# A change to a kernel

A Trainium2 kernel in raw Bass. Each change is traced through the code before it is run; then its result is given, and at the end why.

## The inputs

From the reference program:

~~~python
D_MODEL = 2048
BATCH = 1
SEQ = 512
DEPTH = 1
DEC_BATCH = 8
DEC_SEQ = 16
PAST_LEN = 128
CHUNK = 64
HEAD_DIM = 64
A_HEADS = 16
A_PREV_CHUNKS = 8
A_REL_CLIP = 128
B_Q_HEADS = 16
B_KV_HEADS = 2
B_WINDOW = 128
B_PREV_CHUNKS = B_WINDOW // CHUNK
A_WIDTH = A_HEADS * HEAD_DIM
B_WIDTH = B_Q_HEADS * HEAD_DIM
B_KV_WIDTH = B_KV_HEADS * HEAD_DIM
IN_SPLITS = (A_WIDTH, A_WIDTH, A_WIDTH, B_WIDTH, B_KV_WIDTH, B_KV_WIDTH, D_MODEL, D_MODEL)
IN_COLS = sum(IN_SPLITS)
PEER_HEADS = 8
PEER_KEYS = 128
PEER_EXPERTS = PEER_KEYS * PEER_KEYS
PEER_QDIM = 256
PEER_TOPK = 16
PEER_BLOCK = 128
LN_EPS = 1e-5
DEEPNORM_ALPHA = (2 * DEPTH) ** 0.25
DEEPNORM_BETA = (8 * DEPTH) ** -0.25
kernel_name = "hybrid_chunk_band_attn_peer_streaming_step"
_drawn_inputs = setup_inputs
def setup_inputs(seed: int = 0) -> dict:
    key = jax.random.key(seed)
    ks = jax.random.split(key, 24)
    f32 = jnp.float32
    nrm = lambda k, shape: jax.random.normal(k, shape, dtype=f32)
    la = min(A_PREV_CHUNKS * CHUNK, PAST_LEN)
    lb = min(B_WINDOW, PAST_LEN)
    col_scale = np.ones((IN_COLS,), dtype=np.float32)
    offs = np.cumsum((0,) + IN_SPLITS)
    col_scale[offs[2]:offs[3]] = DEEPNORM_BETA
    col_scale[offs[5]:offs[6]] = DEEPNORM_BETA
    w_in = nrm(ks[4], (D_MODEL, IN_COLS)) * (D_MODEL ** -0.5) * jnp.asarray(col_scale)
    return {
        "x_prompt": nrm(ks[0], (BATCH, SEQ, D_MODEL)),
        "x_sample": nrm(ks[1], (DEC_BATCH, DEC_SEQ, D_MODEL)),
        "cache_a_k": nrm(ks[2], (DEC_BATCH, la, A_HEADS, HEAD_DIM)),
        "cache_a_v": nrm(ks[3], (DEC_BATCH, la, A_HEADS, HEAD_DIM)) * DEEPNORM_BETA,
        "cache_b_k": nrm(ks[5], (DEC_BATCH, lb, B_KV_HEADS, HEAD_DIM)),
        "cache_b_v": nrm(ks[6], (DEC_BATCH, lb, B_KV_HEADS, HEAD_DIM)) * DEEPNORM_BETA,
        "w_in": w_in,
        "rel_bias_table": 0.5 * nrm(ks[7], (A_HEADS, 2 * A_REL_CLIP + 1)),
        "b_sinks": nrm(ks[8], (B_Q_HEADS,)),
        "w_proj_a": nrm(ks[9], (A_WIDTH, D_MODEL)) * (A_WIDTH ** -0.5) * DEEPNORM_BETA,
        "w_proj_b": nrm(ks[10], (B_WIDTH, D_MODEL)) * (B_WIDTH ** -0.5) * DEEPNORM_BETA,
        "w_out": nrm(ks[11], (D_MODEL, D_MODEL)) * (D_MODEL ** -0.5) * DEEPNORM_BETA,
        "ln1_g": 1.0 + 0.05 * nrm(ks[12], (D_MODEL,)),
        "ln1_b": 0.02 * nrm(ks[13], (D_MODEL,)),
        "peer_w_query": nrm(ks[14], (D_MODEL, PEER_HEADS * PEER_QDIM)) * (D_MODEL ** -0.5),
        "peer_sub_keys_1": nrm(ks[15], (PEER_KEYS, PEER_QDIM // 2)) * ((PEER_QDIM // 2) ** -0.5),
        "peer_sub_keys_2": nrm(ks[16], (PEER_KEYS, PEER_QDIM // 2)) * ((PEER_QDIM // 2) ** -0.5),
        "peer_u": nrm(ks[17], (PEER_EXPERTS, D_MODEL)) * (D_MODEL ** -0.5),
        "peer_v": nrm(ks[18], (PEER_EXPERTS, D_MODEL)) * DEEPNORM_BETA,
        "ln2_g": 1.0 + 0.05 * nrm(ks[19], (D_MODEL,)),
        "ln2_b": 0.02 * nrm(ks[20], (D_MODEL,)),
    }
def setup_inputs(seed=0):
    import zlib
    import numpy as np
    out = dict(_drawn_inputs(seed))
    spreads = {}
    factors = {'rel_bias_table': 2.809, 'b_sinks': 4.613, 'ln2_b': 2.874}
    for name, (base, spread) in spreads.items():
        noise = np.random.default_rng([zlib.crc32(name.encode()), seed]).standard_normal(out[name].shape)
        drawn = base * np.exp(spread * noise) if base else spread * noise
        out[name] = __import__('jax').numpy.asarray(drawn.astype(out[name].dtype))
    for name, factor in factors.items():
        out[name] = (out[name] * factor).astype(out[name].dtype)
    return out
~~~

## The kernel

This version passes the check below. Parts that the changes do not touch are left out, as marked.

~~~python
from contextlib import ExitStack
import numpy as np
import concourse.bass as bass
from concourse import mybir
P = 128
D = 2048
KT_N = D // P
SEQ, DEC_B, DEC_T = 512, 8, 16
T = SEQ + DEC_B * DEC_T
HALF = T // 2
NB = T // P
PAST = 128
HD = 64
PAIRS = 8
PH, TOPK, KEYS = 8, 16, 128
EPS = 1e-5
ALPHA = float(2.0 ** 0.25)
SCALE = HD ** -0.5
# ... lines 19 to 26 stand in the diff
U_PROJ = U_GATE + N_GATE
U_OUT = U_PROJ + N_PROJ
U_QUERY = U_OUT + N_OUT
U_PEER = U_QUERY + N_QUERY
UNITS = U_PEER + 2 * EG * GROUPS
ROW_KB, ROW_QA, ROW_QB = 16, 18, 26
class Own:
    def __init__(self, eng, sem, apart):
        self.eng, self.sem, self.apart, self.n, self.off = eng, sem, apart, 0, 0
    def done(self, ins):
        ins.then_inc(self.sem, 1)
        self.n += 1
    def wait(self):
        self.eng.wait_ge(self.sem, self.off + self.n)
    def wait_apart(self):
        self.wait()
        self.eng.sem_inc(self.apart, 1)
    def enter(self, i, per):
        self.start, self.per = self.n, per
        self.off = i * per
# ... lines 47 to 53 stand in the diff
    ds = bass.ds
    with ExitStack() as ctx:
        def dram(name, shape):
            return nc.dram_tensor(name, shape, f32).ap()
        def sb(name, shape, dt=f32):
            return ctx.enter_context(nc.sbuf_tensor(name, shape, dt))
        def sem(name):
            return ctx.enter_context(nc.semaphore(name))
        g_s = dram("gate_scratch", (N_GATE, P, T))
        y_s = dram("attn_scratch", (KT_N, P, T))
# ... lines 64 to 69 stand in the diff
        w_lo = [sb(f"w_lo{s}", [P, D], f32r) for s in range(2)]
# ... lines 71 to 79 stand in the diff
        lnt = sb("lnt", [P, 4 * KT_N])
        small = sb("small", [P, 16])
        ident, ones, iota, bmask = (cst[:, P * i:P * i + P] for i in range(4))
        Rt = R[:, :].rearrange("p (k t) -> p k t", k=KT_N)
# ... lines 84 to 99 left out
        den = [small[:, 10 + s:11 + s] for s in range(2)]
        ev = [W2[:, T * s:T * s + T] for s in range(2)]
        gate_t = [W2[:, 2 * T * (s + 1):2 * T * (s + 2)] for s in range(2)]
# ... lines 103 to 113 stand in the diff
        cand, cand2 = area(3200, 1280), area(4480, 1280)
        val = area(5760, 160).rearrange("p (b s k) -> p b s k", b=NB, s=2)
        idx_f = area(5920, 160).rearrange("p (b s k) -> p b s k", b=NB, s=2)
        pick_g = area(6080, T).rearrange("p (b k) -> p b k", b=NB)
        c_f = [area(6720, 80), area(6800, 80)]
        eq = area(6880, 1280)
        pick_e = [area(8160, T).rearrange("p (b k) -> p b k", b=NB), area(8800, T).rearrange("p (b k) -> p b k", b=NB)]
        idx_u = area(9440, 160).bitcast(u32).rearrange("p (b s k) -> p b s k", b=NB, s=2)
        ci_u = area(9600, 80).bitcast(u32)
        cp_u = [area(9680, 80).bitcast(u32), area(9760, 80).bitcast(u32)]
        psum_g = area(9840, 40)
        top_v = area(9880, 80)
        g_buf = [area(w * GT * KEYS, GT * KEYS).rearrange("p (e t) -> p e t", t=GT) for w in range(2)]
# ... lines 127 to 136 stand in the diff
        hi_done, split_done, unit_done = sem("hi_done"), sem("split_done"), sem("unit_done")
        mv_in = [sem(f"mv_in{q}") for q in range(4)]
        mvh_done, mv_ready = sem("mvh_done"), sem("mv_ready")
        const_in, tab_done = sem("const_in"), sem("tab_done")
        qkv_evac, gate_evac = sem("qkv_evac"), sem("gate_evac")
        qkv_stored = [sem(f"qkv_stored{s}") for s in range(2)]
        gate_stored = [sem(f"gate_stored{s}") for s in range(2)]
        att_in, s_full, s_taken, nmax_ready, e_ready, p_ready = (
            sem(n) for n in ("att_in", "s_full", "s_taken", "nmax_ready", "e_ready", "p_ready"))
        t_full, t_taken, o_full, o_taken, y_stored = (
            sem(n) for n in ("t_full", "t_taken", "o_full", "o_taken", "y_stored"))
        gate_in = [sem(f"gate_in{s}") for s in range(2)]
        sig_done, za_done, z_taken, msum_done = (sem(n) for n in ("sig_done", "za_done", "z_taken", "msum_done"))
        m_stored = [sem(f"m_stored{s}") for s in range(2)]
        x_in = [sem(f"x_in{s}") for s in range(2)]
        r_done = sem("r_done")
        ln = [{n: sem(f"ln{p}_{n}") for n in ("sum", "centered", "squared", "sq_used", "var", "std", "scaled", "out")}
              for p in range(2)]
        y_out_done = sem("y_out_done")
        res_done = sem("res_done")
        q_evac, sc_full, sc_taken, topk_done = (sem(n) for n in ("q_evac", "sc_full", "sc_taken", "topk_done"))
# ... lines 158 to 163 stand in the diff
        dve_own = sem("dve_own")
        dve_apart, pool_apart = sem("dve_apart"), sem("pool_apart")
        STEPS = [(hh, i) for hh in range(2) for i in range(4)] + [(0, "sample"), (1, "sample")]
# ... lines 167 to 182 left out
        def _(sp):
            for s in range(2):
                sp.dma_start(raw[s][:, :], wstream[s]).then_inc(raw_full[s], 16)
            with sp.Fori(1, UNITS // 2) as i:
                for s in range(2):
                    sp.wait_ge(split_done, 2 * i + s - 1)
# ... lines 189 to 191 left out
        def _(pool):
            def split(s, pair):
                pool.wait_ge(raw_full[s], 16 * pair + 16)
                pool.sem_inc(pool_apart, 1)
                pool.tensor_scalar(w_hi[s][:, :], raw[s][:, :], 1.0, 0.0, ALU.mult, ALU.add).then_inc(hi_done, 1)
# ... lines 197 to 208 stand in the diff
                if phase is not None and k % 4 == 0:
                    pe.wait_ge(mv_ready, KT_N * phase + k + 4)
                for n, (a, b) in enumerate(((w_hi, mv_hi), (w_hi, mv_lo), (w_lo, mv_hi))):
# ... lines 212 to 215 left out
            def unit(s, n, free, phase):
                pe.wait_ge(split_done, n + 1)
                pe.wait_ge(*free)
                for k in range(KT_N):
                    last = k_step(s, k, s, 0, KT_N - 1, phase)
                last.then_inc(unit_done, 1)
# ... lines 222 to 224 left out
            def scores(mix, j, t):
                hh, i = STEPS[t]
                rows = slice(HD * hh, HD * hh + HD)
                bank = s_bank[t % 2]
# ... lines 229 to 246 left out
            def cached_scores(mix, j, hh):
                rows = slice(HD * hh, HD * hh + HD)
# ... lines 249 to 318 left out
            with pe.Fori(0, N_PROJ // 2) as i:
                for s in range(2):
                    m = 2 * i + s
                    pe.wait_ge(split_done, U_PROJ + m + 1)
                    for z in range(2):
                        pe.wait_ge(z_taken, 2 * m + z + 1)
                        for k in range(8 * z, 8 * z + 8):
                            last = k_step(s, k, z, 8 * z, 8 * z + 7, 1)
                        last.then_inc((za_done, unit_done)[z], 1)
# ... lines 328 to 347 stand in the diff
                four, one = sc_parts(s)
                for b in range(NB):
                    out = four[:, P * b:P * b + P] if b < 4 else one
                    last = pe.matmul(out, qe[s][:, P * b:P * b + P], subkt[:, KEYS * s:KEYS * s + KEYS],
                                     start=True, stop=True)
                last.then_inc(sc_full, 1)
            with pe.Fori(0, N_QUERY // 2) as i:
                unit(0, U_QUERY + 2 * i, (q_evac, 2 * i + 1), 3)
                pe.wait_ge(split_done, U_QUERY + 2 * i + 2)
                pe.wait_ge(q_evac, 2 * i + 2)
                for k in range(KT_N):
                    last = k_step(1, k, 1, 0, KT_N - 1, 3)
                    if k == 3:
# ... lines 361 to 410 stand in the diff
            act.dma_start(subkt[:, :], subk).then_inc(const_in, 16)
            act.dma_start(sinkt[:, :], sinks).then_inc(const_in, 16)
            act.dma_start(lnt[:, :], lnp).then_inc(const_in, 16)
            def load_moving(src, phase, after):
# ... lines 415 to 447 left out
            def take(mix, j, what):
                kind, t = what
                if kind == "v":
                    src, dst = (t_bank[:, 0:512], vn[:, 0:512]) if t == 0 else (t_bank[:, 0:P], vn[:, 512:T])
                elif kind == "c":
                    src, dst = t_bank[:, 0:P], st_sb[t][:, :]
                else:
                    w = width(mix, STEPS[t][1])
                    src, dst = t_bank[:, 0:w], pt_sb[t % 2][:, 0:w]
# ... lines 457 to 508 left out
            for n in range(2):
                act.wait_ge(t_full, T_BASE["b"] - 1 + n)
                src, dst = (t_bank[:, 0:512], vn[:, 0:512]) if n == 0 else (t_bank[:, 0:P], vn[:, 512:T])
# ... lines 512 to 517 left out
            with act.Fori(0, N_PROJ // 2) as i:
                for s in range(2):
# ... lines 520 to 526 left out
                    act.dma_start(m_s[ds(m, 1)].rearrange("a p t -> p (a t)"), ev[s]).then_inc(m_stored[s], 16)
            load_moving(m_s, 2, ((m_stored[0], 16 * (N_PROJ // 2)), (m_stored[1], 16 * (N_PROJ // 2)), (unit_done, U_OUT)))
            with act.Fori(0, N_OUT // 2) as i:
                for s in range(2):
                    act.wait_ge(r_done, 2 * i + s + 1)
                    act.dma_start(x_res[s], x_t[ds(2 * i + s, 1)].rearrange("a p t -> p (a t)")).then_inc(x_in[s], 16)
            def layer_norm(q, finish):
                for k in range(KT_N):
# ... lines 535 to 547 stand in the diff
            layer_norm(0, lambda k: act.activation(mv_hi[:, k, :], Rt[:, k, :], ACT.Copy).then_inc(mvh_done, 1))
            act.wait_ge(mv_ready, 4 * KT_N)
            act.sem_inc(q_evac, 2)
            act.sem_inc(sc_taken, 2)
            with act.Fori(0, N_QUERY // 2) as i:
                for s in range(2):
                    c = 2 * i + s
                    act.wait_ge(unit_done, U_QUERY + c + 1)
                    act.activation(two(qe[s]), acc(s), ACT.Copy).then_inc(q_evac, 1)
                    act.wait_ge(sc_full, c + 1)
                    act.wait_ge(topk_done, c + 1)
# ... lines 559 to 599 stand in the diff
            def split_low(phase):
                for k in range(KT_N):
                    dve.wait_ge(mvh_done, KT_N * phase + k + 1)
                    dve.tensor_tensor(mv_lo[:, k, :], Rt[:, k, :], mv_hi[:, k, :].bitcast(f32), ALU.subtract) \
# ... lines 604 to 606 left out
            def soft_in(mix, j, t):
                hh, i = STEPS[t]
                w, step = width(mix, i), STEP_BASE[mix] + NS * j + t
                buf, bank = s_sb[t % 2], s_bank[t % 2]
# ... lines 611 to 634 left out
            def soft_out(mix, j, t):
                w = width(mix, STEPS[t][1])
                dve.wait_ge(e_ready, STEP_BASE[mix] + NS * j + t + 1)
                total = rsum[t % 2]
                if mix == "b":
                    own.done(dve.tensor_tensor(den[t % 2], rsum[t % 2], esink[t % 2], ALU.add))
                    own.wait()
                    total = den[t % 2]
# ... lines 643 to 646 left out
            def out_take(mix, j, t, pair):
                hh, i = STEPS[t]
                rows, at = slice(HD * hh, HD * hh + HD), SEQ if i == "sample" else P * i
# ... lines 650 to 669 left out
            with dve.Fori(0, N_PROJ // 2) as i:
                for s in range(2):
# ... lines 672 to 680 left out
                    dve.tensor_tensor(ev[s], ga, gb, ALU.add).then_inc(msum_done, 1)
            split_low(2)
            dve.sem_inc(r_done, 2)
            with dve.Fori(0, N_OUT // 2) as i:
                for s in range(2):
                    m = 2 * i + s
                    dve.wait_ge(x_in[s], 16 * i + 16)
                    dve.wait_ge(unit_done, U_OUT + m + 1)
# ... lines 689 to 707 stand in the diff
                for b in range(NB):
                    last = dve.max(out_v(b)[:, 0:8], src(b))
                own.done(last)
# ... lines 711 to 761 left out
            own.wait()
            gm = cand[:, 0:NB * PH]
            own.done(dve.tensor_copy(gm.unsqueeze(2), g3[:, :, 0:1]))
            own.wait()
            wide = [P, NB * PH, TOPK]
            dve.tensor_tensor(g3, g3, gm.unsqueeze(2).to_broadcast(wide), ALU.subtract).then_inc(gexp_in, 1)
            dve.wait_ge(gexp_done, 1)
            own.done(dve.tensor_reduce(psum_g, g3, AX.X, ALU.add))
            own.wait()
# ... lines 771 to 780 stand in the diff
                        dve.tensor_scalar(oh2[:, n, :], iota, pick_t[2][:, tok], None, ALU.is_equal)
                        last = dve.tensor_scalar(oh1[:, n, :], iota, pick_t[1][:, tok], pick_t[0][:, tok],
                                                 ALU.is_equal, ALU.mult)
# ... lines 784 to 818 stand in the diff
    import concourse.bacc as _bacc
    from concourse import mybir as _mybir
    from concourse.bass_utils import run_bass_kernel_spmd as _run
# ... lines 822 to 824 left out
    x_t = np.ascontiguousarray(x.T).reshape(KT_N, P, T)
    order = np.array([h for j in range(PAIRS) for h in (j, PAIRS + j)])
    def units(w):
        rows, cols = w.shape
# ... lines 829 to 834 left out
    ws = np.empty((UNITS, P, D), f)
    ws[U_QKV:U_GATE] = np.concatenate([units(w) for w in (ka, va, kb, vb, qa, qb)], 0)
    ws[U_GATE:U_PROJ:2] = units(ga)
    ws[U_GATE + 1:U_PROJ:2] = units(gb)
# ... lines 839 to 847 stand in the diff
    cvb = a["cache_b_v"].reshape(DEC_B, PAST, 2 * HD).transpose(1, 0, 2).reshape(P, DEC_B * P)
    rext = np.pad(a["rel_bias_table"], ((0, 0), (0, 383)), mode="edge")[:, ::-1]
    negs = np.full((16, 64, 64), NEG, f)
# ... lines 851 to 853 left out
    bp_b = np.where((seen >= 0) & (seen <= 2), -slope[:, None, None] * np.abs(q + P - c).astype(f), f(NEG)).astype(f)
    bs_b = (-slope[:, None, None] * np.abs(q % DEC_T + PAST - np.arange(144)[None]).astype(f)).astype(f)
    bmask = np.where(q // DEC_T == np.arange(P)[None] // DEC_T, f(0), f(NEG))
    consts = np.concatenate([np.eye(P), np.ones((P, P)), np.tile(np.arange(P), (P, 1)), bmask], 1).astype(f)
    sinks = np.tile(a["b_sinks"][order][None], (P, 1))
    lnp = np.concatenate([a[n].reshape(KT_N, P).T for n in ("ln1_g", "ln1_b", "ln2_g", "ln2_b")], 1)
# ... lines 860 to 866 stand in the diff
        args.append(nc.dram_tensor("in_" + name, arr.shape, _mybir.dt.from_np(arr.dtype), kind="ExternalInput").ap())
    args.append(nc.dram_tensor("out_p", (N_QKV, P, T), _mybir.dt.float32, kind="ExternalOutput").ap())
    args.append(nc.dram_tensor("out_y", (KT_N, P, T), _mybir.dt.float32, kind="ExternalOutput").ap())
    build(nc, *args)
# ... lines 871 to 881 left out
~~~

## The check

Each version is built for the chip and then run in the instruction-level simulator with its race detector on. The run must end, and the outputs must be finite and agree with the reference within bounds. A version can fail by a data race, a semaphore race, a deadlock, NaN or inf, wrong values, a read of memory that it has not written, or a refusal by the build. The simulator fills memory that was never written with NaN and refuses most reads of bytes that still belong to an earlier tile. The race detector takes semaphore waits and drains, with what follows from them, as order. Queue order serves between TensorE's matmuls and transposes, except in the row-tile case below; on another engine it does not order a compute instruction's write after an earlier compute instruction's read, whatever the distance. It also counts as data races, when nothing orders them, two engines on one PSUM bank and 32-partition quadrant, reads included; two matmuls from different row tiles of one tiling mode into one bank and quadrant; and two Pool instructions in which different Q7 cores both read or both write the same 16 partitions, the cores being counted from each operand's start partition. A wait on an engine's compute instruction covers its earlier compute instructions. Most reads of SBUF or PSUM bytes last written under another tensor's name are refused, padding included.

## Change 1, to the kernel above

~~~diff
--- before.py
+++ after.py
@@ -19,8 +19,13 @@
 NEG = -1e30
 EG = 4
 GROUPS = KEYS // EG
-GT = 40
-GBLK = T // GT
+GT = 32
+GBLK = SEQ // GT
+TAIL = 4
+EARLY = 5
+N_EARLY = EG * EARLY
+PICKS = PH * TOPK
+STEPS_G = 2 * PICKS // GROUPS
 N_QKV, N_GATE, N_PROJ, N_OUT, N_QUERY = 34, 32, 16, 16, 16
 U_QKV = 0
 U_GATE = U_QKV + N_QKV
@@ -47,7 +52,7 @@
     def leave(self, trips):
         assert self.n - self.start == self.per, (self.n - self.start, self.per)
         self.n, self.off = self.start + self.per * trips, 0
-def build(nc, x_t, wstream, cka, cva, ckb, cvb, rext, negs, bp_b, bs_b, sinks, lnp, subk, consts, pt_out, y_out):
+def build(nc, x_t, wstream, u_rows, v_rows, cka, cva, ckb, cvb, rext, negs, bp_b, bs_b, sinks, lnp, subk, consts, pt_out, y_out):
     f32, f32r, u32 = mybir.dt.float32, mybir.dt.float32r, mybir.dt.uint32
     ALU, ACT = mybir.AluOpType, mybir.ActivationFunctionType
     AX = mybir.AxisListType
@@ -64,6 +69,7 @@
         m_s = dram("merge_scratch", (KT_N, P, T))
         bp_a = dram("bias_prompt_a", (16, P, 512))
         bs_a = dram("bias_sample_a", (16, P, 144))
+        a_s = dram("early_act", (N_EARLY, P, SEQ))
         G_s = dram("gate_matrix", (GBLK, P, KEYS, GT))
         raw = [sb(f"w_raw{s}", [P, D]) for s in range(2)]
         w_hi = [sb(f"w_hi{s}", [P, D], f32r) for s in range(2)]
@@ -71,9 +77,10 @@
         mv_hi = sb("mv_hi", [P, KT_N, T], f32r)
         mv_lo = sb("mv_lo", [P, KT_N, T], f32r)
         R = sb("work", [P, KT_N * T])
-        ww_hi = sb("ww_hi", [P, EG, T], f32r)
-        ww_lo = sb("ww_lo", [P, EG, T], f32r)
-        W2 = sb("work2", [P, 6 * T])
+        ww_hi = sb("ww_hi", [P, EG, SEQ], f32r)
+        ww_lo = sb("ww_lo", [P, EG, SEQ], f32r)
+        W2 = sb("work2", [P, 5120])
+        idx8 = sb("idx8", [P, STEPS_G], u32)
         cst = sb("cst", [P, 4 * P])
         subkt = sb("subkt", [P, 2 * KEYS])
         sinkt = sb("sinkt", [P, 16])
@@ -103,11 +110,16 @@
         x_res = [W2[:, 2 * T + T * s:3 * T + T * s] for s in range(2)]
         mean_t, rstd_t = W2[:, 0:T], W2[:, T:2 * T]
         sq_t = x_res
-        pick_t = [W2[:, T * q:T * q + T] for q in range(3)]
-        oh1 = W2[:, 3 * T:3 * T + 8 * P].rearrange("p (n e) -> p n e", n=8)
+        act_t = [W2[:, SEQ * s:SEQ * s + SEQ] for s in range(2)]
+        pick_t = [W2[:, SEQ * (q + 2):SEQ * (q + 3)] for q in range(3)]
+        oh1 = W2[:, 5 * SEQ:5 * SEQ + 8 * P].rearrange("p (n e) -> p n e", n=8)
         oh2 = ww_hi[:, :, :].rearrange("p e t -> p (e t)")[:, 0:8 * P].rearrange("p (n e) -> p n e", n=8)
-        act_t = ev
-        G4 = W2[:, 2 * T:6 * T].rearrange("p (b e t) -> p b e t", b=GBLK, e=EG)
+        G4 = W2[:, 2 * SEQ:6 * SEQ].rearrange("p (b e t) -> p b e t", b=GBLK, e=EG)
+        r_acc = R[:, 0:KT_N * SEQ].rearrange("p (k t) -> p k t", k=KT_N)
+        r_smp = R[:, KT_N * SEQ:KT_N * T].rearrange("p (k t) -> p k t", k=KT_N)
+        rows_t = [W2[:, 6 * SEQ:10 * SEQ], R[:, KT_N * SEQ:KT_N * T]]
+        gate_n, idx_n, act_n = cst[:, 3 * P:4 * P], subkt[:, 0:P].bitcast(u32), subkt[:, P:2 * P]
+        dots = sb("dots", [P, STEPS_G])
         qe = [area(0, T), area(T, T)]
         sc_sb = [area(1280, T), area(1920, T)]
         sc2 = area(2560, T)
@@ -127,10 +139,15 @@
         banks = ctx.enter_context(nc.psum_tensor("banks", [P, 8, 512], f32))
         def acc(s):
             return banks[:, 2 * s:2 * s + 2, 0:HALF]
+        nat = banks[:, 4:8, :].rearrange("p b c -> p (b c)")
         def two(ap):
             return ap.rearrange("p (a t) -> p a t", a=2)
         s_bank = [banks[:, 4, :], banks[:, 5, :]]
         t_bank, o_bank = banks[:, 6, :], banks[:, 7, :]
+        ln_parts = [[(lambda k, h=h: Rt[:, k, HALF * h:HALF * h + HALF], slice(HALF * h, HALF * h + HALF),
+                      lambda z, h=h: acc(z)[:, h, :]) for h in range(2)],
+                    [(lambda k: r_acc[:, k, :], slice(0, SEQ), lambda z: banks[:, 2 * z, 0:SEQ]),
+                     (lambda k: r_smp[:, k, :], slice(SEQ, T), lambda z: banks[:, 2 * z + 1, 0:T - SEQ])]]
         def sc_parts(s):
             return banks[:, 4 + 2 * s, :], banks[:, 5 + 2 * s, 0:P]
         raw_full = [sem(f"raw_full{s}") for s in range(2)]
@@ -158,6 +175,12 @@
         gexp_in, gexp_done, picks_done, picks_full, picks_taken = (
             sem(n) for n in ("gexp_in", "gexp_done", "picks_done", "picks_full", "picks_taken"))
         oh_ready, g_full, g_evac = sem("oh_ready"), sem("g_full"), sem("g_evac")
+        act_stored = [sem(f"act_stored{s}") for s in range(2)]
+        act_in = [sem(f"act_in{s}") for s in range(2)]
+        rows_in = [sem(f"rows_in{s}") for s in range(2)]
+        idx_ready, idx8_ready, rows_used, nat_ready, act_n_ready, act_n_gelu, nat_out, nat_t, smp_ready = (
+            sem(n) for n in ("idx_ready", "idx8_ready", "rows_used", "nat_ready", "act_n_ready", "act_n_gelu",
+                             "nat_out", "nat_t", "smp_ready"))
         g_stored = [sem(f"g_stored{w}") for w in range(2)]
         g4_in, gelu_done, w_prod, wwh_done, w_ready, part_done, out_evac = (
             sem(n) for n in ("g4_in", "gelu_done", "w_prod", "wwh_done", "w_ready", "part_done", "out_evac"))
@@ -197,12 +220,40 @@
                 pool.wait_ge(hi_done, 2 * pair + s + 1)
                 pool.tensor_tensor(w_lo[s][:, :], raw[s][:, :], w_hi[s][:, :].bitcast(f32), ALU.subtract) \
                     .then_inc(split_done, 1)
+            def split_next(s, pair):
+                pool.wait_ge(unit_done, 2 * pair + s - 1)
+                split(s, pair)
             for s in range(2):
                 split(s, 0)
-            with pool.Fori(1, UNITS // 2) as i:
-                for s in range(2):
-                    pool.wait_ge(unit_done, 2 * i + s - 1)
-                    split(s, i)
+            with pool.Fori(1, (U_PEER + N_EARLY) // 2) as i:
+                for s in range(2):
+                    split_next(s, i)
+            def gather(table, g, c):
+                if c == 0:
+                    pool.wait_ge(idx8_ready, g + 1)
+                pool.wait_ge(rows_used, STEPS_G * g + c + 1)
+                pool.sem_inc(pool_apart, 1)
+                pool.indirect_dma_start(rows_t[c % 2], None, table,
+                                        bass.IndirectOffsetOnAxis(ap=idx8[:, c:c + 1], axis=0)) \
+                    .then_inc(rows_in[c % 2], 16)
+            def group_indices(g, first):
+                for s in range(2):
+                    pool.wait_ge(rows_in[s], 16 * (STEPS_G // 2) * g)
+                pool.sem_inc(pool_apart, 1)
+                pool.tensor_copy(idx8[:, :], idx_n[:, ds(STEPS_G * (g - first), STEPS_G)]).then_inc(idx8_ready, 1)
+            pool.wait_ge(idx_ready, 1)
+            with pool.Fori(0, EARLY) as g:
+                group_indices(g, 0)
+                for v in range(EG):
+                    split_next(v % 2, (U_PEER + N_EARLY) // 2 + 2 * g + v // 2)
+                    gather(u_rows, g, 2 * v)
+                    gather(u_rows, g, 2 * v + 1)
+            for table, lo, hi in ((u_rows, EARLY, GROUPS // 2), (v_rows, GROUPS // 2, GROUPS)):
+                with pool.Fori(lo, hi) as g:
+                    group_indices(g, 0 if table is u_rows else GROUPS // 2)
+                    for n in range(2 * EG):
+                        split_next(n % 2, U_PEER // 2 + EG * g + n // 2)
+                        gather(table, g, n)
         @block.tensor
         def _(pe):
             def k_step(s, k, dst, k_first, k_last, phase):
@@ -328,20 +379,18 @@
             with pe.Fori(0, N_OUT // 2) as i:
                 for s in range(2):
                     unit(s, U_OUT + 2 * i + s, (r_done, 2 * i + s + 1), 2)
-            def layer_norm(q, ready):
-                pe.wait_ge(*ready)
+            def layer_norm(q, ready, total):
                 for k in range(KT_N):
-                    for h in range(2):
-                        last = pe.matmul(acc(0)[:, h, :], ones, Rt[:, k, HALF * h:HALF * h + HALF],
-                                         start=(k == 0), stop=(k == KT_N - 1))
+                    pe.wait_ge(ready, total(k))
+                    for (src, cols, out) in ln_parts[q]:
+                        last = pe.matmul(out(0), ones, src(k), start=(k == 0), stop=(k == KT_N - 1))
                 last.then_inc(ln[q]["sum"], 1)
                 for k in range(KT_N):
                     pe.wait_ge(ln[q]["squared"], k + 1)
-                    for h in range(2):
-                        last = pe.matmul(acc(1)[:, h, :], ones, sq_t[k % 2][:, HALF * h:HALF * h + HALF],
-                                         start=(k == 0), stop=(k == KT_N - 1))
+                    for (src, cols, out) in ln_parts[q]:
+                        last = pe.matmul(out(1), ones, sq_t[k % 2][:, cols], start=(k == 0), stop=(k == KT_N - 1))
                     last.then_inc(ln[q]["sq_used"], 1)
-            layer_norm(0, (r_done, N_OUT + 2))
+            layer_norm(0, r_done, lambda k: k + 3)
             def key_scores(s, c):
                 pe.wait_ge(q_evac, c + 3)
                 pe.wait_ge(sc_taken, c + 1)
@@ -361,50 +410,83 @@
                         key_scores(0, 2 * i)
                 last.then_inc(unit_done, 1)
                 key_scores(1, 2 * i + 1)
+            def act_step(s, k, bank):
+                for n, (a, b) in enumerate(((w_hi, mv_hi), (w_hi, mv_lo), (w_lo, mv_hi))):
+                    last = pe.matmul(banks[:, bank, :], a[s][:, P * k:P * k + P], b[:, k, 0:SEQ],
+                                     start=(k == 0 and n == 0), stop=(k == KT_N - 1 and n == 2))
+                if k == KT_N - 1:
+                    last.then_inc(unit_done, 1)
             pe.wait_ge(sc_taken, 2 + N_QUERY)
             pe.wait_ge(q_evac, 2 + N_QUERY)
+            for n in range(TAIL):
+                pe.wait_ge(split_done, U_PEER + n + 1)
+                if n >= 2:
+                    pe.wait_ge(gelu_done, n - 1)
+                for k in range(KT_N):
+                    act_step(n % 2, k, n % 2)
             pe.wait_ge(picks_done, 1)
             for q, src in enumerate((pick_g, pick_e[0], pick_e[1])):
-                four, one = sc_parts(q) if q < 2 else (banks[:, 0, :], banks[:, 1, 0:P])
-                for b in range(NB):
-                    last = pe.transpose(four[:, P * b:P * b + P] if b < 4 else one, src[:, b, :], ident)
+                for b in range(SEQ // P):
+                    last = pe.transpose(banks[:, 4 + q, P * b:P * b + P], src[:, b, :], ident)
                 last.then_inc(picks_full, 1)
             pe.wait_ge(picks_taken, 3)
+            for k in range(KT_N):
+                for n, part in enumerate((mv_hi, mv_lo)):
+                    last = pe.matmul(nat[:, P * k:P * k + P], part[:, k, SEQ:T].bitcast(f32), ident,
+                                     start=(n == 0), stop=(n == 1))
+            last.then_inc(nat_ready, 1)
             pe.sem_inc(g_full, 2)
             with pe.Fori(0, GBLK // 2) as i:
                 for q in range(2 * GT // 4):
-                    pe.wait_ge(oh_ready, 20 * i + q + 1)
-                    pe.wait_ge(g_evac, 20 * i + q + 1)
+                    for k in (2 * q, 2 * q + 1):
+                        s, n = k // KT_N, TAIL + 2 * i + k // KT_N
+                        if k % KT_N == 0:
+                            pe.wait_ge(split_done, U_PEER + n + 1)
+                            pe.wait_ge(gelu_done, n - 1)
+                        act_step(s, k % KT_N, s)
+                    pe.wait_ge(oh_ready, 16 * i + q + 1)
+                    pe.wait_ge(g_evac, 16 * i + q + 1)
                     for t in range(4):
                         n = 4 * (q % 2) + t
-                        last = pe.matmul(banks[:, q % 4, P * t:P * t + P], oh2[:, n, :].bitcast(f32), oh1[:, n, :],
+                        last = pe.matmul(banks[:, 2 + q % 2, P * t:P * t + P], oh2[:, n, :].bitcast(f32), oh1[:, n, :],
                                          start=True, stop=True)
                     last.then_inc(g_full, 1)
-            pe.wait_ge(g_evac, 4 + T // 4)
-            with pe.Fori(0, GROUPS) as g:
-                for e in range(EG):
-                    free = ((out_evac, 16 * g), (out_evac, 16 * g + 1), (gelu_done, 4 * g + 1), (gelu_done, 4 * g + 2))[e]
-                    unit(e % 2, U_PEER + 8 * g + e, free, None)
+            pe.wait_ge(g_evac, 2 + SEQ // 4)
+            pe.wait_ge(gelu_done, N_EARLY)
+            def out_units(g, first, early):
                 for v in range(EG):
                     s = v % 2
-                    pe.wait_ge(split_done, U_PEER + 8 * g + EG + v + 1)
+                    pe.wait_ge(split_done, first + v + 1)
                     for d in range(4):
                         dt = 4 * v + d
-                        if dt < 2:
-                            pe.wait_ge(gelu_done, 4 * g + 3 + dt)
+                        if dt < 4 and not early:
+                            pe.wait_ge(gelu_done, 4 * g + dt + 1)
                         else:
-                            pe.wait_ge(out_evac, 16 * g + dt)
+                            pe.wait_ge(out_evac, 16 * g + dt + 1)
                         for e in range(EG):
                             if dt == 0:
                                 pe.wait_ge(w_ready, 4 * g + e + 3)
                             for n, (a, b) in enumerate(((w_hi, ww_hi), (w_hi, ww_lo), (w_lo, ww_hi))):
-                                for h in range(2):
-                                    at = P * (EG * d + e)
-                                    last = pe.matmul(acc(dt % 2)[:, h, :], a[s][:, at:at + P],
-                                                     b[:, e, HALF * h:HALF * h + HALF],
-                                                     start=(e == 0 and n == 0), stop=(e == EG - 1 and n == 2))
+                                at = P * (EG * d + e)
+                                last = pe.matmul(banks[:, dt % 4, :], a[s][:, at:at + P], b[:, e, :],
+                                                 start=(e == 0 and n == 0), stop=(e == EG - 1 and n == 2))
                         last.then_inc(unit_done if d == 3 else part_done, 1)
-            layer_norm(1, (res_done, KT_N))
+            with pe.Fori(0, EARLY) as g:
+                out_units(g, U_PEER + N_EARLY + EG * g, True)
+            with pe.Fori(EARLY, GROUPS) as g:
+                for e in range(EG):
+                    pe.wait_ge(split_done, U_PEER + 8 * g + e + 1)
+                    pe.wait_ge(out_evac, 16 * g + e + 1)
+                    for k in range(KT_N):
+                        act_step(e % 2, k, e)
+                out_units(g, U_PEER + 8 * g + EG, False)
+            pe.wait_ge(out_evac, 4 + KT_N * GROUPS)
+            pe.wait_ge(nat_out, 1)
+            for k in range(KT_N):
+                last = pe.transpose(banks[:, k // 4, P * (k % 4):P * (k % 4) + P], rows_t[0][:, P * k:P * k + P], ident)
+            last.then_inc(nat_t, 1)
+            pe.wait_ge(smp_ready, 1)
+            layer_norm(1, res_done, lambda k: k + 1)
         @block.scalar
         def _(act):
             act.dma_start(cst[:, :], consts).then_inc(const_in, 16)
@@ -535,13 +617,18 @@
                     act.wait_ge(ln[q]["centered"], k + 1)
                     if k >= 2:
                         act.wait_ge(ln[q]["sq_used"], k - 1)
-                    act.activation(sq_t[k % 2], Rt[:, k, :], ACT.Square).then_inc(ln[q]["squared"], 1)
+                    for (src, cols, out) in ln_parts[q]:
+                        last = act.activation(sq_t[k % 2][:, cols], src(k), ACT.Square)
+                    last.then_inc(ln[q]["squared"], 1)
                 act.wait_ge(ln[q]["var"], 1)
                 act.activation(rstd_t, rstd_t, ACT.Sqrt).then_inc(ln[q]["std"], 1)
+                gain, shift = 2 * KT_N * q, 2 * KT_N * q + KT_N
                 for k in range(KT_N):
                     act.wait_ge(ln[q]["scaled"], k + 1)
-                    act.activation(Rt[:, k, :], Rt[:, k, :], ACT.Identity, bias=lnt[:, 2 * KT_N * q + KT_N + k:][:, 0:1],
-                                   scale=lnt[:, 2 * KT_N * q + k:][:, 0:1]).then_inc(ln[q]["out"], 1)
+                    for (src, cols, out) in ln_parts[q]:
+                        last = act.activation(src(k), src(k), ACT.Identity, bias=lnt[:, shift + k:shift + k + 1],
+                                              scale=lnt[:, gain + k:gain + k + 1])
+                    last.then_inc(ln[q]["out"], 1)
                     act.wait_ge(ln[q]["out"], k + 1)
                     finish(k)
             act.wait_ge(const_in, 64)
@@ -559,41 +646,80 @@
                     four, one = sc_parts(s)
                     act.activation(sc_sb[s][:, 0:512], four, ACT.Copy)
                     act.activation(sc_sb[s][:, 512:T], one, ACT.Copy).then_inc(sc_taken, 1)
+            def early_activation(n, s, trip):
+                act.wait_ge(unit_done, U_PEER + n + 1)
+                act.wait_ge(act_stored[s], 16 * trip)
+                act.activation(act_t[s], banks[:, s, :], ACT.Gelu).then_inc(gelu_done, 1)
+                act.wait_ge(gelu_done, n + 1)
+                act.dma_start(a_s[ds(n, 1)].rearrange("a p t -> p (a t)"), act_t[s]).then_inc(act_stored[s], 16)
+            for n in range(TAIL):
+                early_activation(n, n % 2, n // 2)
             act.wait_ge(gexp_in, 1)
             flat = pick_g.rearrange("p b k -> p (b k)")
             act.activation(flat, flat, ACT.Exp).then_inc(gexp_done, 1)
             for q in range(3):
                 act.wait_ge(picks_full, q + 1)
-                four, one = sc_parts(q) if q < 2 else (banks[:, 0, :], banks[:, 1, 0:P])
-                act.activation(pick_t[q][:, 0:512], four, ACT.Copy)
-                act.activation(pick_t[q][:, 512:T], one, ACT.Copy).then_inc(picks_taken, 1)
-            act.sem_inc(g_evac, 4)
+                act.activation(pick_t[q], banks[:, 4 + q, :], ACT.Copy).then_inc(picks_taken, 1)
+            act.sem_inc(g_evac, 2)
             with act.Fori(0, GBLK // 2) as i:
                 for q in range(2 * GT // 4):
-                    w, qq = q // 10, q % 10
-                    act.wait_ge(g_full, 20 * i + q + 3)
+                    w, qq = q // 8, q % 8
+                    act.wait_ge(g_full, 16 * i + q + 3)
                     if qq == 0:
                         act.wait_ge(g_stored[w], 16 * i)
                     act.activation(g_buf[w][:, :, 4 * qq:4 * qq + 4],
-                                   banks[:, q % 4, :].rearrange("p (t e) -> p e t", t=4), ACT.Copy).then_inc(g_evac, 1)
-                    if qq == 9:
-                        act.wait_ge(g_evac, 20 * i + q + 5)
+                                   banks[:, 2 + q % 2, :].rearrange("p (t e) -> p e t", t=4), ACT.Copy).then_inc(g_evac, 1)
+                    if qq == 7:
+                        act.wait_ge(g_evac, 16 * i + q + 3)
                         act.dma_start(G_s[ds(2 * i + w, 1)].rearrange("a p e t -> p (a e t)"),
                                       g_buf[w].rearrange("p e t -> p (e t)")).then_inc(g_stored[w], 16)
+                    if q in (8, 15):
+                        early_activation(TAIL + 2 * i + q // 15, q // 15, TAIL // 2 + i)
             for w in range(2):
                 act.wait_ge(g_stored[w], 16 * (GBLK // 2))
-            with act.Fori(0, GROUPS) as g:
+                act.wait_ge(act_stored[w], 16 * (N_EARLY // 2))
+            def load_gates(g):
                 act.wait_ge(w_prod, 4 * g)
                 act.dma_start(G4.rearrange("p b e t -> p b (e t)"),
                               G_s[:, :, ds(EG * g, EG), :].rearrange("b p e t -> p b (e t)")).then_inc(g4_in, 16)
+            def high_part(g, e):
+                act.wait_ge(w_prod, 4 * g + e + 1)
+                act.activation(ww_hi[:, e, :], act_t[e % 2], ACT.Copy).then_inc(wwh_done, 1)
+            with act.Fori(0, EARLY) as g:
+                load_gates(g)
+                def load_act(e):
+                    act.wait_ge(w_ready, 4 * g + e + 1)
+                    act.dma_start(act_t[e % 2], a_s[ds(EG * g + e, 1)].rearrange("a p t -> p (a t)")) \
+                        .then_inc(act_in[e % 2], 16)
+                load_act(0)
+                load_act(1)
+                act.wait_ge(unit_done, U_PEER + N_EARLY + EG * g)
+                for e in range(EG):
+                    high_part(g, e)
+                    if e < 2:
+                        load_act(e + 2)
+            def main_group(g):
+                load_gates(g)
                 for e in range(EG):
                     act.wait_ge(unit_done, U_PEER + 8 * g + e + 1)
                     act.wait_ge(w_ready, 4 * g + e + 1)
-                    act.activation(two(act_t[e % 2]), acc(e % 2), ACT.Gelu).then_inc(gelu_done, 1)
-                    act.wait_ge(w_prod, 4 * g + e + 1)
-                    act.activation(ww_hi[:, e, :], act_t[e % 2], ACT.Copy).then_inc(wwh_done, 1)
-            layer_norm(1, lambda k: act.dma_start(y_out[k], Rt[:, k, :]).then_inc(y_out_done, 16))
-            act.wait_ge(y_out_done, 16 * KT_N)
+                    act.activation(act_t[e % 2], banks[:, e, :], ACT.Gelu).then_inc(gelu_done, 1)
+                    high_part(g, e)
+            with act.Fori(EARLY, GROUPS // 2) as g:
+                main_group(g)
+            act.wait_ge(act_n_ready, 1)
+            act.activation(act_n, act_n, ACT.Gelu).then_inc(act_n_gelu, 1)
+            with act.Fori(GROUPS // 2, GROUPS) as g:
+                main_group(g)
+            act.wait_ge(nat_t, 1)
+            for n in range(4):
+                last = act.activation(rows_t[1][:, SEQ * n:SEQ * n + SEQ], banks[:, n, :], ACT.Copy)
+            last.then_inc(smp_ready, 1)
+            def store_y(k):
+                for (src, cols, out) in ln_parts[1]:
+                    act.dma_start(y_out[k, :, cols], src(k)).then_inc(y_out_done, 16)
+            layer_norm(1, store_y)
+            act.wait_ge(y_out_done, 16 * 2 * KT_N)
         @block.vector
         def _(dve):
             own = Own(dve, dve_own, dve_apart)
@@ -689,19 +815,29 @@
                     dve.scalar_tensor_tensor(two(R[:, ds(T * m, T)]), two(x_res[s]), ALPHA, acc(s), ALU.mult, ALU.add) \
                         .then_inc(r_done, 1)
             def layer_norm(q):
+                wide = [(cols, [out(z) for z in range(2)]) for (src, cols, out) in ln_parts[q]]
                 dve.wait_ge(ln[q]["sum"], 1)
-                own.done(dve.tensor_scalar(two(mean_t), acc(0), 1.0 / D, None, ALU.mult))
+                for cols, out in wide:
+                    last = dve.tensor_scalar(mean_t[:, cols], out[0], 1.0 / D, None, ALU.mult)
+                own.done(last)
                 own.wait()
+                parts = ln_parts[q] if q else [(lambda k: Rt[:, k, :], slice(0, T), None)]
                 for k in range(KT_N):
-                    dve.tensor_tensor(Rt[:, k, :], Rt[:, k, :], mean_t, ALU.subtract).then_inc(ln[q]["centered"], 1)
+                    for (src, cols, _) in parts:
+                        last = dve.tensor_tensor(src(k), src(k), mean_t[:, cols], ALU.subtract)
+                    last.then_inc(ln[q]["centered"], 1)
                 dve.wait_ge(ln[q]["sq_used"], KT_N)
-                dve.tensor_scalar(two(rstd_t), acc(1), 1.0 / D, EPS, ALU.mult, ALU.add).then_inc(ln[q]["var"], 1)
+                for cols, out in wide:
+                    last = dve.tensor_scalar(rstd_t[:, cols], out[1], 1.0 / D, EPS, ALU.mult, ALU.add)
+                last.then_inc(ln[q]["var"], 1)
                 dve.wait_ge(ln[q]["std"], 1)
                 own.done(dve.reciprocal(rstd_t, rstd_t))
                 own.wait()
                 dve.wait_ge(ln[q]["centered"], KT_N)
                 for k in range(KT_N):
-                    dve.tensor_tensor(Rt[:, k, :], Rt[:, k, :], rstd_t, ALU.mult).then_inc(ln[q]["scaled"], 1)
+                    for (src, cols, _) in parts:
+                        last = dve.tensor_tensor(src(k), src(k), rstd_t[:, cols], ALU.mult)
+                    last.then_inc(ln[q]["scaled"], 1)
             layer_norm(0)
             split_low(3)
             def top16(n, src, alt, out_v, out_i):
@@ -771,10 +907,14 @@
             own.done(dve.reciprocal(psum_g, psum_g))
             own.wait()
             dve.tensor_tensor(g3, g3, psum_g.unsqueeze(2).to_broadcast(wide), ALU.mult).then_inc(picks_done, 1)
+            dve.wait_ge(picks_done, 1)
+            dve.tensor_copy(gate_n, pick_g[:, NB - 1, :])
+            dve.scalar_tensor_tensor(idx_n, pick_e[0][:, NB - 1, :], float(KEYS), pick_e[1][:, NB - 1, :],
+                                     ALU.mult, ALU.add).then_inc(idx_ready, 1)
             dve.wait_ge(picks_taken, 3)
             with dve.Fori(0, GBLK // 2) as i:
                 for q in range(2 * GT // 4):
-                    dve.wait_ge(g_full, 20 * i + q + 1)
+                    dve.wait_ge(g_full, 16 * i + q + 1)
                     for t in range(4):
                         n = 4 * (q % 2) + t
                         tok = ds(2 * GT * i + 4 * q + t, 1)
@@ -784,35 +924,89 @@
                     last.then_inc(oh_ready, 1)
             for w in range(2):
                 dve.wait_ge(g_stored[w], 16 * (GBLK // 2))
-            dve.memset(R[:, :], 0.0).then_inc(out_evac, 1)
+            dve.wait_ge(nat_ready, 1)
+            dve.memset(R[:, 0:KT_N * SEQ], 0.0).then_inc(out_evac, 1)
             dve.wait_ge(out_evac, 1)
+            dve.sem_inc(out_evac, 3)
             dve.sem_inc(w_ready, 2)
-            with dve.Fori(0, GROUPS) as g:
-                dve.wait_ge(g4_in, 16 * g + 16)
-                for e in range(EG):
-                    dve.wait_ge(gelu_done, 4 * g + e + 1)
-                    a3 = act_t[e % 2].rearrange("p (b t) -> p b t", b=GBLK)
-                    dve.tensor_tensor(a3, a3, G4[:, :, e, :], ALU.mult).then_inc(w_prod, 1)
-                    dve.wait_ge(wwh_done, 4 * g + e + 1)
-                    dve.tensor_tensor(ww_lo[:, e, :], act_t[e % 2], ww_hi[:, e, :].bitcast(f32), ALU.subtract) \
-                        .then_inc(w_ready, 1)
-                for dt in range(KT_N):
-                    v, d = dt // 4, dt % 4
+            dve.sem_inc(rows_used, 2)
+            def gather_step(table, g, c):
+                rows = rows_t[c % 2]
+                dve.wait_ge(rows_in[c % 2], 16 * (STEPS_G // 2 * g + c // 2 + 1))
+                if table == "u":
+                    ins = dve.tensor_tensor_reduce(rows, rows, nat, 1.0, 0.0, ALU.mult, ALU.add, dots[:, c:c + 1])
+                else:
+                    dve.wait_ge(rows_used, STEPS_G * g + c + 2)
+                    w = act_n[:, ds(STEPS_G * (g - GROUPS // 2) + c, 1)]
+                    ins = dve.scalar_tensor_tensor(nat, rows, w, nat, ALU.mult, ALU.add)
+                ins.then_inc(rows_used, 1)
+                if table == "u" and c == STEPS_G - 1:
+                    dve.wait_ge(rows_used, STEPS_G * g + c + 3)
+                    own.done(dve.tensor_copy(act_n[:, ds(STEPS_G * g, STEPS_G)], dots[:, :]))
+                    own.wait()
+            def product(g, e):
+                a3 = act_t[e % 2].rearrange("p (b t) -> p b t", b=GBLK)
+                dve.tensor_tensor(a3, a3, G4[:, :, e, :], ALU.mult).then_inc(w_prod, 1)
+                dve.wait_ge(wwh_done, 4 * g + e + 1)
+                dve.tensor_tensor(ww_lo[:, e, :], act_t[e % 2], ww_hi[:, e, :].bitcast(f32), ALU.subtract) \
+                    .then_inc(w_ready, 1)
+            def add_out(g, v, first):
+                for d in range(4):
+                    dt = 4 * v + d
                     if d < 3:
                         dve.wait_ge(part_done, 12 * g + 3 * v + d + 1)
                     else:
-                        dve.wait_ge(unit_done, U_PEER + 8 * g + EG + v + 1)
-                    dve.tensor_tensor(two(Rt[:, dt, :]), two(Rt[:, dt, :]), acc(dt % 2), ALU.add).then_inc(out_evac, 1)
-            dve.wait_ge(out_evac, 1 + KT_N * GROUPS)
+                        dve.wait_ge(unit_done, first + v + 1)
+                    dve.tensor_tensor(r_acc[:, dt, :], r_acc[:, dt, :], banks[:, dt % 4, :], ALU.add) \
+                        .then_inc(out_evac, 1)
+            with dve.Fori(0, EARLY) as g:
+                own.enter(g, 1)
+                dve.wait_ge(g4_in, 16 * g + 16)
+                for e in range(EG):
+                    dve.wait_ge(act_in[e % 2], 16 * (2 * g + e // 2 + 1))
+                    product(g, e)
+                for v in range(EG):
+                    gather_step("u", g, 2 * v)
+                    gather_step("u", g, 2 * v + 1)
+                    add_out(g, v, U_PEER + N_EARLY + EG * g)
+                own.leave(EARLY)
+            def main_group(table, g):
+                dve.wait_ge(g4_in, 16 * g + 16)
+                for e in range(EG):
+                    gather_step(table, g, e)
+                    dve.wait_ge(gelu_done, 4 * g + e + 1)
+                    product(g, e)
+                for v in range(EG):
+                    gather_step(table, g, EG + v)
+                    add_out(g, v, U_PEER + 8 * g + EG)
+            with dve.Fori(EARLY, GROUPS // 2) as g:
+                own.enter(g - EARLY, 1)
+                main_group("u", g)
+                own.leave(GROUPS // 2 - EARLY)
+            own.wait()
+            own.done(dve.memset(nat, 0.0))
+            own.wait()
+            dve.sem_inc(act_n_ready, 1)
+            dve.wait_ge(act_n_gelu, 1)
+            own.done(dve.tensor_tensor(act_n, act_n, gate_n, ALU.mult))
+            own.wait()
+            with dve.Fori(GROUPS // 2, GROUPS) as g:
+                main_group("v", g)
+            dve.wait_ge(rows_used, 2 + STEPS_G * GROUPS)
+            dve.tensor_copy(rows_t[0], nat).then_inc(nat_out, 1)
+            dve.wait_ge(out_evac, 4 + KT_N * GROUPS)
+            dve.wait_ge(smp_ready, 1)
             for part in (mv_hi, mv_lo):
-                for k in range(KT_N):
-                    last = dve.scalar_tensor_tensor(Rt[:, k, :], part[:, k, :].bitcast(f32), ALPHA, Rt[:, k, :],
+                own.done(dve.scalar_tensor_tensor(r_smp, part[:, :, SEQ:T].bitcast(f32), ALPHA, r_smp, ALU.mult, ALU.add))
+                own.wait()
+            for k in range(KT_N):
+                for part in (mv_hi, mv_lo):
+                    last = dve.scalar_tensor_tensor(r_acc[:, k, :], part[:, k, 0:SEQ].bitcast(f32), ALPHA, r_acc[:, k, :],
                                                     ALU.mult, ALU.add)
-                    if part is mv_lo:
-                        last.then_inc(res_done, 1)
-                if part is mv_hi:
-                    own.done(last)
-                    own.wait()
+                    if part is mv_hi:
+                        own.done(last)
+                        own.wait()
+                last.then_inc(res_done, 1)
             dve.wait_ge(res_done, KT_N)
             layer_norm(1)
 def kernel(**inputs):
@@ -839,9 +1033,12 @@
     ws[U_PROJ:U_OUT] = units(np.concatenate([a["w_proj_a"], wpb], 0))
     ws[U_OUT:U_QUERY] = units(a["w_out"])
     ws[U_QUERY:U_PEER] = units(a["peer_w_query"])
-    peer = ws[U_PEER:].reshape(GROUPS, 2, EG, P, D)
-    peer[:, 0] = a["peer_u"].reshape(GROUPS, EG, KEYS, KT_N, P).transpose(0, 1, 4, 3, 2).reshape(GROUPS, EG, P, D)
-    peer[:, 1] = a["peer_v"].reshape(GROUPS, EG, KEYS, 4, 4, P).transpose(0, 3, 2, 4, 1, 5).reshape(GROUPS, 4, P, D)
+    u = a["peer_u"].reshape(GROUPS, EG, KEYS, KT_N, P).transpose(0, 1, 4, 3, 2).reshape(GROUPS, EG, P, D)
+    v = a["peer_v"].reshape(GROUPS, EG, KEYS, 4, 4, P).transpose(0, 3, 2, 4, 1, 5).reshape(GROUPS, EG, P, D)
+    ws[U_PEER:U_PEER + N_EARLY] = u[:EARLY].reshape(-1, P, D)
+    ws[U_PEER + N_EARLY:U_PEER + 2 * N_EARLY] = v[:EARLY].reshape(-1, P, D)
+    late = ws[U_PEER + 2 * N_EARLY:].reshape(GROUPS - EARLY, 2, EG, P, D)
+    late[:, 0], late[:, 1] = u[EARLY:], v[EARLY:]
     cka = a["cache_a_k"].reshape(DEC_B, PAST, PAIRS, 2 * HD).transpose(2, 3, 0, 1).reshape(PAIRS, P, DEC_B * PAST)
     cva = a["cache_a_v"].reshape(DEC_B, PAST, PAIRS, 2 * HD).transpose(2, 1, 0, 3).reshape(PAIRS, P, DEC_B * P)
     ckb = a["cache_b_k"].reshape(DEC_B, PAST, 2 * HD).transpose(2, 0, 1).reshape(P, DEC_B * PAST)
@@ -860,7 +1057,7 @@
     subk = np.concatenate([a["peer_sub_keys_1"].T, a["peer_sub_keys_2"].T], 1)
     nc = _bacc.Bacc("TRN2", target_bir_lowering=False, num_devices=1)
     arrays, args = {}, []
-    for name, arr in (("x_t", x_t), ("wstream", ws), ("cka", cka), ("cva", cva), ("ckb", ckb), ("cvb", cvb),
+    for name, arr in (("x_t", x_t), ("wstream", ws), ("u_rows", a["peer_u"]), ("v_rows", a["peer_v"]), ("cka", cka), ("cva", cva), ("ckb", ckb), ("cvb", cvb),
                       ("rext", rext), ("negs", negs), ("bp_b", bp_b), ("bs_b", bs_b), ("sinks", sinks), ("lnp", lnp),
                       ("subk", subk), ("consts", consts)):
         arrays["in_" + name] = np.ascontiguousarray(arr)
~~~

### Trace

1. Hunks in order.
- Constants: GT 40→32, GBLK 16→SEQ/32=16, TAIL 4, EARLY 5, N_EARLY 20, PICKS 128, STEPS_G 8.
- Inputs `u_rows`, `v_rows`; DRAM `a_s`.
- SBUF: `ww_hi/lo` [4,512], `W2` 5120 columns, `idx8`, `dots`. Views: `act_t` 0:1024, `pick_t` 1024:2560, `oh1` 2560:3584, `G4` 1024:3072, `rows_t[0]` 3072:5120, `rows_t[1]` = R 8192:10240, `idx_n`/`act_n` in `subkt`, `gate_n` in `cst`.
- PSUM: `nat` on banks 4-7; `ln_parts`.
- Semaphores for rows, indices, early activations and the natural-layout path.
- Pool: `split_next`, `gather`, `group_indices`.
- TensorE: per-k layer-norm waits, four tail units, early units mixed with the gate matmuls, `out_units` over banks 0-3, final transposes.
- ScalarE: early activations and their stores, reload, `main_group`, sample copy, split y stores.
- VectorE: layer norm in parts, `gather_step`, `product`, `add_out`, residual per k.
- Host: unit order and the two row tables.

2. Space. In bytes per partition: mv_hi+mv_lo 81920, R 40960, raw/w_hi/w_lo 49152, ww 16384, W2 20480, cst 2048, subkt 1024, sinkt+lnt+small 384, idx8+dots 64. The sum is 212416 against about 212800 (about 208 KiB, the usable size the Trainium skill gives under "SBUF — State Buffer"). The total fits by about 400 bytes.

3. Unit numbering. U_PEER = 34+32+16+16+16 = 114. Pool's first loop ends at pair 66 (unit 133). Early trips take pairs 67+2g+v//2, hence 67..76 (units 134..153). Late trips start at 57+20=77 and end at 57+124+3=184, with UNITS/2 = 185. The host puts u[:5] at 114..133, v[:5] at 134..153, and the rest from 154 = 114+8*5. All three agree.

4. Tail and gate loop. Tail unit 2 waits `gelu_done` 1, so bank 0 has been read. In trip i at q=0, n=4+2i waits 3+2i, which covers unit n-2. At q=8, n=5+2i waits 4+2i, met by ScalarE's q=15 in trip i-1. Bank 2+q%2 waits `g_evac` 16i+q+1 = 2+(16i+q-1), hence the evacuation of q-2. The one-hot slot waits `g_full` 16i+q+1, also q-2. The last token is 64*7+60+3=511. Stores with n=4 wait 32 on `act_stored[0]`, two stores. These counts match.

5. Do `gate_n` and `idx_n` read `pick_g` (6080..) and `pick_e[0]` while ScalarE writes `g_buf[1]` (4096..8192)? ScalarE's writes follow `g_full`, whose matmuls follow `oh_ready` on later VectorE instructions, which covers the two reads. `nat` is written after `picks_taken` 3, and banks 6-7 were freed by `sc_taken` 18. Each `start` clears bits only after the preceding column group has ended.

6. Early groups. `load_act(e)` waits `w_ready` 4g+e+1 = 2+(4g+e-1), the finish of e-2. `high_part` waits on `unit_done` 134+4g, all output units of g-1. Output dt waits `out_evac` 16g+dt+1 = 4+(16g+dt-3), the evacuation of dt-4; the initial 1+3 serves dt 0..3. `act_in` asks 16(2g+e//2+1), one load in flight per slot.

7. Main groups. At g=5, e=0: bank 0 waits `out_evac` 81 = 4+76+1, the evacuation of dt 12 in g=4. Gelu yields 21 = 4*5+1. At g=31 the last count is 4+512=516, as the tail demands.

8. Can Pool and VectorE block each other? Gather c waits `rows_used` 8g+c+1, which is step c-2. In group g, split 6 needs unit 4 done; that unit needs the four products, which need gathers 0..3, issued after splits needing at most unit 1. Split 7 needs unit 5, which needs `add_out(0)`, behind gather 4, issued already. `group_indices(g+1)` waits 64(g+1) on both row semaphores, all gathers issued. The cycle does not close.

9. Gather data. `idx8` is rewritten only after all its DMAs land. `dots` is copied after `rows_used` 8g+10 = 2+8(g+1), and `own.wait()` precedes the next group. The `own` count is one per trip in both u loops. The v step waits 8g+c+2 before reading `nat` again. `nat` is the single PSUM tensor input each time. The expert index e1*128+e2 equals (4g+e)*128+key on the host.

10. End. `rows_t[0]` is written after `rows_used` 258. Transposes go to banks 0-3 after `out_evac` 516; ScalarE copies 512 columns per bank into the [16,128] view, then `smp_ready`. `layer_norm(1)` follows `smp_ready`, and its `res_done` waits k+1 cover the earlier `r_smp` writes too.

11. Layer norm 0 on TensorE. The removed code had `pe.wait_ge(*ready)` with `(r_done, N_OUT + 2)` = 18. The new call is `layer_norm(0, r_done, lambda k: k + 3)`, so the first matmul waits only for 3. That wait covers the read of `Rt[:, 0, :]`: two initial credits plus m=0. What of its destination, `out(0)` = `acc(0)`, banks 0 and 1?

12. Run the end of the N_OUT loop. Unit m=14 (s=0) writes `acc(0)`. Unit m=15 waits `(r_done, 2 * i + s + 1)` = 16 = 2+14, so VectorE has finished m=0..13. VectorE's m=14 instruction, `dve.scalar_tensor_tensor(two(R[:, ds(T * m, T)]), two(x_res[s]), ALPHA, acc(s), ...)`, brings `r_done` to 17. It also waits for `x_in[0]`, a DMA. TensorE finishes unit 15, sees `r_done` ≥ 3 already true, and issues `matmul(out(0), ones, src(0), start=True)` into banks 0 and 1.

13. Does another wait order them? `split_done` comes from Pool, whose waits are `raw_full`, `hi_done` and `unit_done`, none from VectorE's m=14. `mv_ready` for phase 2 was met by `split_low(2)` before the loop. The first TensorE wait that covers m=14 is k=14 (value 17), fourteen k steps too late. The duration of unit 15 is time, not a wait. The Trainium skill on "PSUM — Partial Sum Buffer" asks that PSUM be semaphore-guarded by bank and quadrant, since TensorE writing while VectorE reads there collides. Here the very bytes are overwritten as well.

14. Weighing. The missing edge holds on every build: VectorE's read of `acc(0)` for m=14 against TensorE's layer-norm write at k=0. It occurs before any PEER code. The other traced counts close, and the values would probably be right if timing favours VectorE, but the detector counts waits and drains, not timing. The forecast is a data race on PSUM banks 0 and 1 at the start of layer norm 0.

Verdict before the run: it fails with a data race (chance of passing: 6 in 100).

### Result

The version failed with a data race.

~~~text
PsumBankConflict: PSUM bank conflict (core 0): PE WRITE(banks) and the earlier DVE READ(banks) both use PSUM bank 0, partitions 0-31, and nothing orders them: the earlier instruction is DVE instruction #1135 and engine PE is only synchronized with DVE instructions through #1134.
Prior Instruction I-5753 : DVE TensorScalarPtr out=[dt.float32@work_set:R[DVE_tmp_5751][[10240, 128], [1, 640]]] in=[dt.float32@work2_set+1280:[[5120, 128], [1, 640]], 1.189207115002721, dt.float32@banks_set:[[4096, 128], [512, 2], [1, 320]]] op0=AluOpType.mult reverse0=False op1=AluOpType.add reverse1=False apply_transpose=False is_tensor_scalar_addr=False is_scalar_tensor_tensor=True is_tensor_tensor_scan=False negate_second_output=False  update:S[r_done]++1
Current Instruction I-2133 :  PE Matmult wait:S[r_done]>=3 out=[dt.float32@banks_set:[[4096, 128], [1, 320]]] in=[dt.float32@work_set:[[10240, 128], [1, 320]], dt.float32@cst_set+128:[[512, 128], [1, 128]]] start_tensor_calc=True stop_tensor_calc=False tile_size=(128, 128) tile_position=(0, 0) 
~~~

## Trying a fix

Steps 11 to 13 found it. DVE #1135 is the m=14 `scalar_tensor_tensor` reading `acc(0)`; the Matmult waiting `r_done` >= 3 is layer norm 0 at k=0, ordered only through #1134, m=13. The first wait must cover m=14, count 2+15 = `N_OUT + 1`; `acc(1)` stays covered by k=15.

~~~diff
--- before.py
+++ after.py
@@ -391,5 +391,5 @@
                         last = pe.matmul(out(1), ones, sq_t[k % 2][:, cols], start=(k == 0), stop=(k == KT_N - 1))
                     last.then_inc(ln[q]["sq_used"], 1)
-            layer_norm(0, r_done, lambda k: k + 3)
+            layer_norm(0, r_done, lambda k: max(k + 3, N_OUT + 1))
             def key_scores(s, c):
                 pe.wait_ge(q_evac, c + 3)
~~~

The k=0 matmul now waits for 17, so the m=14 read of banks 0 and 1 has ended; m=15 reads only banks 2 and 3, and k=15 still waits for 18. VectorE's m=14 needs only `x_in[0]` and a unit already issued, so no deadlock arises, and no space is added. Layer norm 1 has `smp_ready` before its first write. The risk is a fault in the PEER code, which the run never reached, or in left-out lines. Chance of passing: 81 in 100.

The patched version passed the check.

The run confirms that a first wait of 17 closes the race and that the check finds no further fault in the PEER code; the patched version was not run on a chip. The patch cures the fault without more order than the banks need. It gives up the overlap of the first sums with the m=14 residual; only the k=15 sums wait for m=15. No other printed place needs the same repair.

## Why change 1 failed

Splitting the wait by source slice left the destination, `acc(0)`, unguarded until k=14. The message's rule decides the case, and the Trainium skill's PSUM page agrees: semaphore-guard PSUM by bank and quadrant. Before the change, the single wait for `N_OUT + 2` = 18 put every residual read ahead of the first sum.

The fault could show on a chip too: it does not arbitrate, so a late VectorE read can collide or read overwritten sums. Unit 15's duration makes that timing-dependent.

The trace in hindsight. The forecast was right, and steps 11 to 13 decided it. The message confirms the pair of engines, the bank and the wait value.

Step 2's total sums the printed allocations. The patched version's pass shows, under this check, that no refusal, race, deadlock or wrong value came from the places that steps 2 to 10 examined: space, unit numbering, gather order and the final transposes among them. The trace named no second fault, and none showed.

To carry over. When one wait before a loop is split into smaller per-iteration waits for the source, check what else the old wait covered, in particular the last read by another engine of the PSUM bank that the first iteration overwrites.
